# A change to a kernel

A Trainium2 kernel in raw Bass. Each change is traced through the code before it is run; then its result is given, and at the end why.

## The inputs

From the reference program:

~~~python
D_MODEL = 1024
BATCH = 1
SEQ = 512
DEPTH = 1
CHUNK = 64
POOL_WIDTH = D_MODEL // 2
POOL_GROUPS = 4
POOL_GROUP_DIM = POOL_WIDTH // POOL_GROUPS
POOL_WINDOWS = (2, 4, 8, 16)
CONV_WIDTH = D_MODEL // 2
CONV_K = 31
D_FF = 4 * D_MODEL
IN_COLS = POOL_WIDTH + 2 * CONV_WIDTH + 2 * D_MODEL
EPS = 1e-6
NSA_HEADS = 8
NSA_KV_GROUPS = 2
NSA_HPG = NSA_HEADS // NSA_KV_GROUPS
NSA_HEAD_DIM = 64
N_NSA_BRANCH = 3
CMP_LEN = 32
CMP_STRIDE = 16
CMP_HIDDEN = 128
SLC_LEN = 64
SLC_TOPK = 16
WINDOW = 512
Q_BLOCK = 128
FORCE_SCORE = 1.0e4
GLA_HEADS = 4
GLA_DK = 64
GLA_DV = 128
GLA_GATE_RANK = 16
GLA_GATE_TAU = 16.0
GLA_CHUNK = 64
ROPE_THETA = 500000.0
ROPE_DIM = NSA_HEAD_DIM // 4
D_FF_2 = (8 * D_MODEL + 3 * 256 - 1) // (3 * 256) * 256
NEG_INF = -1e30
NSA_Q_COLS = NSA_HEADS * NSA_HEAD_DIM
NSA_KV_COLS = N_NSA_BRANCH * 2 * NSA_KV_GROUPS * NSA_HEAD_DIM
NSA_GATE_COLS = NSA_HEADS * N_NSA_BRANCH
GLA_QK_COLS = GLA_HEADS * GLA_DK
GLA_V_COLS = GLA_HEADS * GLA_DV
def setup_inputs(seed=0):
    out = dict(first_inputs(seed))
    for name, value in second_inputs(seed + 1).items():
        if name != "x":
            out[name + "_2"] = value
    return out
def setup_inputs(seed=0):
    import zlib
    import numpy as np
    out = dict(_drawn_inputs(seed))
    spreads = {}
    factors = {'conv_b': 2.851,
     'conv_ln_b': 5.95,
     'norm_mix_2': 6.48,
     'cmp_pe_k_2': 8.0,
     'cmp_pe_v_2': 38.038,
     'cmp_k_w1_2': 3.97,
     'cmp_k_w2_2': 4.038,
     'gla_gate_b_2': 5.708,
     'gla_norm_2': 8.0,
     'norm_ffn_2': 17.057}
    for name, (base, spread) in spreads.items():
        noise = np.random.default_rng([zlib.crc32(name.encode()), seed]).standard_normal(out[name].shape)
        drawn = base * np.exp(spread * noise) if base else spread * noise
        out[name] = jnp.asarray(drawn.astype(out[name].dtype))
    for name, factor in factors.items():
        out[name] = (out[name] * factor).astype(out[name].dtype)
    return out
~~~

## The kernel

This version passes the check below. Parts that the changes do not touch are left out, as marked.

~~~python
import itertools
import numpy as np
import concourse.bass as bass
from concourse import mybir
from contextlib import ExitStack
P = 128
T = 512
D = 1024
KT = D // P
TT = T // P
POOL_G = 4
CONV_K = 31
# ... lines 13 to 40 left out
    def wait(self, eng, back=0):
# ... lines 42 to 75 left out
def build(nc, a, out):
    f32, f32r, bf16 = mybir.dt.float32, mybir.dt.float32r, mybir.dt.bfloat16
    ALU, ACT, AX = mybir.AluOpType, mybir.ActivationFunctionType, mybir.AxisListType
    ADD, SUB, MUL, MAX = ALU.add, ALU.subtract, ALU.mult, ALU.max
# ... lines 80 to 101 left out
    SB = 105
    SQ = [at(f"sq{i}", [T], f32, SB + 2 * i) for i in range(2)]
    HS = [at(f"h_now{i}", [T], f32, SB + 4 + 2 * i) for i in range(2)]
# ... lines 105 to 140 left out
    def S(name):
        if name not in sems:
            sems[name] = ctx.enter_context(nc.semaphore(name))
        return sems[name]
    raw_ready = [S(f"raw_ready{i}") for i in range(RING)]
    evac = [S(f"evacuated{i}") for i in range(4)]
    PH, s_at, b_at = {}, 0, 0
    for name, n, bps in [("in", 14, 2), ("pool_out", 2, 4), ("conv_out", 2, 4), ("wo", 4, 2)] + \
            [("up0", 4, 2), ("up1", 4, 2), ("down0", 4, 2), ("up2", 4, 2), ("down1", 4, 2), ("up3", 4, 2),
             ("down2", 4, 2), ("down3", 4, 2)] + \
            [("small", 1, 1), ("gla", 6, 2), ("nsa", 5, 2), ("merge_b", 4, 2), ("merge_a", 4, 2), ("branch2", 4, 4), ("wout", 4, 2),
             ("fup0", 8, 2), ("fup1", 8, 2), ("fdown0", 4, 2), ("fup2", 6, 2), ("fdown1", 4, 2), ("fdown2", 4, 2)]:
        PH[name] = (s_at, n, b_at, bps)
        s_at, b_at = s_at + n, b_at + n * bps
    N_SLABS = s_at
    BLOCKS_BEFORE = []
    for s0, n, b0, bps in PH.values():
        BLOCKS_BEFORE += [b0 + j * bps for j in range(n)]
    BLOCKS_BEFORE.append(b_at)
# ... lines 160 to 167 left out
    def evac_at(m, i=0, per=0):
        return evac[m % 4], m // 4 + 2 + i * (per // 4)
    EARLY = {PH["up0"][0] + 1: 0, PH["up0"][0] + 2: 1, PH["small"][0]: 2}
# ... lines 171 to 180 left out
    def part(t, s):
        if s == PH["small"][0]:
# ... lines 183 to 208 left out
    SQH = [SQ[0][:], SQ[1][:], KL[:, 0, :], KL[:, 1, :]]
# ... lines 210 to 213 left out
    QR, QT = at("q_raw", [4, T], f32, R1 + 66), at("q_rope", [4, T], f32, R1 + 32)
    KR, VT = at("k_rope", [2, T], f32, R1 + 74), at("v_tokens", [2, TT, P], f32, R1 + 78)
    RAWC = at("kv_cmp_raw", [2, T], f32, R1 + 82)
    RK = at("k_swapped", [2, T], f32, SB + 10)
    COS, SIN = at("cos", [T], f32, SB + 8), at("sin", [T], f32, R1 + 86)
# ... lines 219 to 252 left out
    def _(sp):
        for t in range(TT):
            sp.dma_start(XTOK[:, t, :], a["x"][0, t * P:(t + 1) * P, :]).then_inc(S(f"x_loaded{t}"), 16)
        def load(s, pieces):
            assert len(pieces) == PIECES[s]
            if s in EARLY:
                if s == PH["small"][0]:
# ... lines 260 to 262 left out
                for dst, src in pieces:
                    sp.dma_start(dst, src).then_inc(S(f"up_raw_ready{EARLY[s]}"), 16)
# ... lines 265 to 267 left out
            for dst, src in pieces:
                sp.dma_start(dst, src).then_inc(raw_ready[SLOT[s]], 16)
# ... lines 270 to 277 left out
        for c in range(CC):
# ... lines 279 to 281 left out
            if c == 1:
                for dst, src in [(RECIP[:], a["c_recip"].rearrange("p (g n) -> p g n", n=16)),
# ... lines 284 to 286 left out
                    sp.dma_start(dst, src).then_inc(S("consts_loaded"), 16)
# ... lines 288 to 303 left out
        s0 = PH["small"][0]
# ... lines 305 to 316 left out
        for j, q in enumerate((2, 3, 0, 1)):
            if j == 3:
                mk = BLOCKS_BEFORE[PH["nsa"][0]]
                sp.wait_ge(S("swap_zeroed"), 2)
                for k in (2, 4, 6, 7, 8, 9):
                    sp.wait_ge(*evac_at(mk + k))
                for swapped, x in ((RK, KR), (QT, QR)):
                    for base in (0, HD):
                        for half in (0, 8):
                            sp.dma_start(swapped[base + half:base + half + 8, :, :],
                                         x[base + 8 - half:base + 16 - half, :, :]).then_inc(S("swapped"), 16)
# ... lines 328 to 357 left out
    def _(pe):
# ... lines 359 to 369 left out
        def slab(s, hi, lo, kts=range(KT), ready=None):
            pe.wait_ge(S("lo_done"), s + 1)
            for b in range(2):
                gemm(s, BLOCKS_BEFORE[s] + b, kts, P * b, hi, lo, ready if b == 0 else None)
# ... lines 374 to 377 left out
        def first_slab(s, blocks, hi_base, lo_base):
            m = BLOCKS_BEFORE[s]
# ... lines 380 to 440 left out
        s, m = PH["in"][0] + 13, BLOCKS_BEFORE[PH["in"][0] + 13]
# ... lines 442 to 481 left out
        mean_rows(SQ[1][:], False, True).then_inc(S("mean_ready"), 1)
# ... lines 483 to 519 left out
        mean_rows(SQ[1][:], False, True).then_inc(S("mean_ready"), 1)
# ... lines 521 to 528 left out
        s0, _, m0, _ = PH["small"]
# ... lines 530 to 555 left out
        pe.wait_ge(*evac_at(m0))
# ... lines 557 to 568 left out
        def v_head(hd):
            pe.wait_ge(*evac_at(BLOCKS_BEFORE[s0 + 3] + hd))
# ... lines 571 to 592 left out
        def half(j, b):
            s = s0 + j
            m = BLOCKS_BEFORE[s] + b
# ... lines 596 to 598 left out
        def v_branch(i):
            pe.wait_ge(*evac_at(BLOCKS_BEFORE[s0 + 7] + 3 + 2 * i))
# ... lines 601 to 644 left out
        for hd in range(GLA_H):
# ... lines 646 to 650 left out
        for hd in range(GLA_H):
# ... lines 652 to 654 left out
        pe.wait_ge(*evac_at(BLOCKS_BEFORE[s0 + 11] + 1))
# ... lines 656 to 664 left out
        def gate_part(x, first, last):
            s = s0 + 12 + x // 2
            m, b = BLOCKS_BEFORE[s] + x % 2, x % 2
# ... lines 668 to 694 left out
        for t in range(TT):
            for q in range(4):
                o = P * t + 32 * q
                for g in range(2):
                    mm = nc.tensor.matmul(banks[g][:, o:o + N_CMP], QR[64 * g:64 * g + 64, q, t * P:(t + 1) * P],
# ... lines 700 to 712 left out
        def gate_matmuls(first, last):
            for x in range(first, last):
# ... lines 715 to 718 left out
                if x % 24 == 0:
                    if bl < 2:
                        for b in range(mM - 4, mM):
                            if b % 4 == bl:
                                pe.wait_ge(*evac_at(b))
                    else:
                        pe.wait_ge(*evac_at(m - 2))
# ... lines 726 to 730 left out
        def scores(step):
# ... lines 732 to 737 left out
            if t:
                for g in range(2):
                    rows = slice(64 * g, 64 * g + 64)
                    nc.tensor.matmul(banks[g][:, 0:w], QT[rows, q, w:w + P], KR[rows, i, 0:w], start=False, stop=False)
            for g in range(2):
                rows = slice(64 * g, 64 * g + 64)
                nc.tensor.matmul(banks[g][:, w:w + P], QT[rows, q, w:w + P], KR[rows, i, w:w + P],
# ... lines 745 to 769 left out
        pe.wait_ge(S("ropes_ready"), 6)
# ... lines 771 to 773 left out
        for b in range(mM - 4, mM):
            if b % 4 >= 2:
                pe.wait_ge(*evac_at(b))
# ... lines 777 to 790 left out
        for bl in (6, 7):
            pe.wait_ge(*evac_at(mM + bl))
# ... lines 793 to 805 left out
        mean_rows(SQ[1][:], False, True).then_inc(S("mean_ready"), 1)
# ... lines 807 to 826 left out
        for t in range(TT):
            mm = nc.tensor.matmul(M[3][:, t:t + 1], SQ[1][:, t * P:(t + 1) * P], INV[1024][:, 0:1], start=False, stop=t == TT - 1)
        mm.then_inc(S("mean_ready"), 1)
        out_tile(2)
        pe.wait_ge(*evac_at(b0 + KT - 1))
# ... lines 832 to 836 left out
    def _(act):
        act.dma_start(SETUP[:], a["setup"].rearrange("p (n c) -> p n c", c=P)).then_inc(S("setup_loaded"), 16)
        root = Count(S("root_ready"))
        def split_hi(s):
            if s < N_SLABS:
                act.wait_ge(*raw_full(s))
                if s in PREV:
                    act.wait_ge(S("block_full"), BLOCKS_BEFORE[PREV[s] + 1])
# ... lines 845 to 851 left out
        def run(name, evacuate, lo_slab=0, slabs=None):
# ... lines 853 to 855 left out
            for i in range(n // 2):
                for j in range(2):
                    s = s0 + 2 * i + j + 1
                    if s == PH["small"][0]:
# ... lines 860 to 889 left out
        for c in range(CC):
# ... lines 891 to 894 left out
            if c >= 2:
                act.wait_ge(*evac_at(m - 5))
# ... lines 897 to 929 left out
        for c in range(CC):
# ... lines 931 to 933 left out
            nc.scalar.activation(SQ[c % 2][:], CV[:, c, :], ACT.Tanh, scale=0.5).then_inc(S("ln_tanh"), 1)
# ... lines 935 to 941 left out
        for k in range(KT):
            act.wait_ge(S("merged_ready"), k + 1)
            nc.scalar.activation(HHI[:, k, :], HS[k % 2][:], ACT.Copy, scale=0.5).then_inc(S("hhi_ready"), 1)
# ... lines 945 to 947 left out
        for k in range(KT):
# ... lines 949 to 958 left out
            nc.scalar.activation(SQ[k % 2][:], G[m % 4][:], ACT.Square).then_inc(S("wo_squared"), 1)
# ... lines 960 to 973 left out
        def up_evac(ch):
            def evacuate(j, m, i):
                r = ch * KT + j + 4 * i
                act.wait_ge(*evac_at(m, i, 4))
# ... lines 978 to 986 left out
        def last_square(base):
            def evacuate(j, m, i):
                act.wait_ge(*evac_at(m, i, 4))
                act.wait_ge(S("sq_added"), base + max(j, 1) + 4 * i)
                nc.scalar.activation(SQ[j % 2][:], Y[:, j + 4 * i, :], ACT.Square).then_inc(S("ysq_ready"), 1)
# ... lines 992 to 1006 left out
        split_hi(PH["small"][0] + 2)
# ... lines 1008 to 1015 left out
        s0, _, m0, _ = PH["small"]
        A_, same = nc.scalar.activation, Count(S("scalar_step"))
        def split(j):
            split_hi(s0 + j)
        def copy_out(m, dst, func=ACT.Copy, **kw):
            full(m)
            A_(dst, G[m % 4][:], func, **kw).then_inc(evac[m % 4], 1)
# ... lines 1023 to 1025 left out
        for j in range(2):
            act.wait_ge(read[2 + j], 1)
            same.inc(A_(SQ[j][:], QL[:, j, :], ACT.Abs))
        act.wait_ge(S("ones_ready"), 1)
        for j in range(2):
            same.wait(act, 1)
            same.inc(A_(SQ[j][:], SQ[j][:], ACT.Exp, scale=-1.0))
        for j in range(2):
            same.wait(act, 1 - j)
            A_(HS[j][:], SQ[j][:], ACT.Ln, bias=ONEB[:]).then_inc(S("softplus_ready"), 1)
        split(4)
        act.wait_ge(*evac_at(m0 + 3))
        act.wait_ge(*evac_at(m0 + 4))
        for hd in range(2):
            copy_out(m0 + 5 + hd, VS[hd][:])
        split(5)
        def v_out(hd):
            act.wait_ge(S("v_T"), hd + 1)
            A_(VG[:, :, hd, :], M[hd][:].rearrange("p (c d) -> p c d", d=P), ACT.Copy).then_inc(read[hd], 1)
        for hd in range(2):
            v_out(hd)
        for hd in range(2):
            copy_out(m0 + 7 + hd, VS[hd][:])
        split(6)
        def r_out(hd):
            full(m0 + 9 + hd)
            A_(RG[:, hd, :], G[(m0 + 9 + hd) % 4][:], ACT.Tanh, scale=0.5).then_inc(S("r_tanh"), 1)
        def level(l):
            for j in range(2):
                act.wait_ge(S("dd_ready"), 2 * l + j + 1)
                same.inc(A_(HS[j][:], HS[j][:], ACT.Abs))
                same.wait(act)
                if l:
                    act.wait_ge(S("ql_ready"), 2 * l - 1 + j)
                    act.wait_ge(S("kl_ready"), 2 * l - 1 + j)
                A_(SQ[j][:], HS[j][:], ACT.Exp, scale=-1.0 / 16).then_inc(S("decay_ready"), 1)
        mk = BLOCKS_BEFORE[s0 + 7]
        dests = [RAWC[:, 0, :], RAWC[:, 1, :], KR[:, 0, :], VS[0][:], KR[:, 1, :], VS[1][:]] + [QR[:, q, :] for q in range(4)]
        r_out(0)
        r_out(1)
        level(0)
        v_out(2)
        v_out(3)
        split(7)
        r_out(2)
        level(1)
        r_out(3)
        split(8)
        for k in range(7):
            copy_out(mk + k, dests[k], scale=1.0 if k < 6 else HD ** -0.5)
            if k % 2:
                split(9 + k // 2)
            for i in range(2):
                if k == 4 + 2 * i:
                    act.wait_ge(S("vb_T"), i + 1)
                    A_(VT[:, i, :, :], M[0][:].rearrange("p (c d) -> p c d", d=P), ACT.Copy).then_inc(read[0], 1)
            if k < LEVELS - 2:
                level(k + 2)
            elif k == LEVELS - 2:
                for j in range(2):
                    act.wait_ge(S("dd_ready"), 2 * LEVELS + j + 1)
                    same.inc(A_(HS[j][:], HS[j][:], ACT.Abs))
                    same.wait(act)
                    act.wait_ge(S("ql_ready"), 2 * LEVELS - 1 + j)
                    act.wait_ge(S("kl_ready"), 2 * LEVELS - 1 + j)
                    A_(SQ[j][:], HS[j][:], ACT.Exp, scale=-1.0 / 16).then_inc(S("decay_ready"), 1)
        for j in range(2):
            act.wait_ge(S("kl_ready"), 2 * LEVELS + 1 + j)
            A_(SQ[j][:], CUM[:, j, :], ACT.Exp, scale=1.0 / 16).then_inc(S("q_decay"), 1)
            A_(EL[:, j, :], CUM[:, j, P - 1:T:P], ACT.Exp, scale=1.0 / 16).then_inc(S("chunk_decay"), 1)
        def q_out(k):
            copy_out(mk + k, dests[k], scale=HD ** -0.5)
        def gate_out(x):
            m = BLOCKS_BEFORE[s0 + 12] + x
            copy_out(m, GT[:, KT + (x + 4) % KT, :], ACT.Tanh, scale=0.5)
        q_out(7)
        split(12)
        for j in range(2):
            act.wait_ge(S("k_T"), j + 1)
            A_(KTOK[:, :, j * P:(j + 1) * P], M[j][:].rearrange("p (c d) -> p c d", d=P), ACT.Copy).then_inc(read[j], 1)
        q_out(8)
        q_out(9)
        split(13)
        act.wait_ge(S("gla_out_full"), 4)
        for hd in range(GLA_H):
            A_(OSB[:, hd, :], M[hd][:], ACT.Copy).then_inc(read[hd], 1)
        for hd in range(GLA_H):
            act.wait_ge(read[hd], (13, 12, 12, 12)[hd])
            A_(SQH[hd], OSB[:, hd, :], ACT.Square).then_inc(S("gla_sq_ready"), 1)
        act.wait_ge(S("gla_mean"), GLA_H)
        A_(RS4[:], M[0][:], ACT.Sqrt, bias=EPSB[:]).then_inc(read[0], 1)
        split(14)
        A_(TMP16[:, 0:1], EPSB[:], ACT.Tanh)
# ... lines 1119 to 1126 stand in the diff
        act.wait_ge(S("hidden_T"), 1)
        A_(HXT[:].rearrange("p k n -> p (k n)"), M[3][:, 0:P], ACT.Copy).then_inc(read[3], 1)
        act.wait_ge(S("ob_lo_ready"), 4)
        gate_out(4)
        gate_out(5)
        split(16)
        for g in range(2):
            act.wait_ge(read[2 + g], 15)
            x = PC[:, :, 4 * g:4 * g + 4, :]
            A_(x, x, ACT.Exp).then_inc(S("cmp_probs"), 1)
        for p in range(2):
            act.wait_ge(S("probs_T_full"), 2 * (p + 1))
            A_(PCT[p][:], M[p][:].rearrange("p (c d) -> p c d", d=P), ACT.Copy).then_inc(read[p], 1)
        gate_out(6)
        gate_out(7)
        sM, _, mM, _ = PH["merge_a"]
        def a_out(bl):
            full(mM + bl)
            A_(GT[:, bl, :], G[bl % 2][:], ACT.Tanh, scale=0.5).then_inc(evac[(mM + bl) % 4], 1)
        def probs(step):
            t, q = step // 8, step % 4
            w = (t + 1) * P
            for g in range(2):
                act.wait_ge(S("neg_ready"), 2 * step + g + 1)
                if step >= 2:
                    act.wait_ge(S("probs_T_full"), 2 * step + 1 + g)
                A_(PB[q % 2][:, g, 0:w], SCORE[step % 2][g][:, 0:w], ACT.Exp, bias=NG[q % 2][:, g:g + 1],
                   accum_out=SUM[q % 2][:, g:g + 1]).then_inc(S("exp_done"), 1)
        def scale_probs(step):
            t, q = step // 8, step % 4
            act.wait_ge(S("factor_ready"), step + 1)
            for g in range(2):
                x = PB[q % 2][:, g, 0:(t + 1) * P]
                A_(x, x, ACT.Copy, scale=FS[q % 2][:, g:g + 1]).then_inc(S("probs_scaled"), 1)
        def oa_hi(t):
            act.wait_ge(S("pv_done"), 8 * t + 8)
            A_(OAHI[:, :, t * P:(t + 1) * P], M[3][:].rearrange("p (q n) -> p q n", n=P), ACT.Copy).then_inc(S("oa_hi_ready"), 1)
        probs(0)
        probs(1)
        scale_probs(0)
        for step in range(STEPS):
            if step + 1 < STEPS:
                scale_probs(step + 1)
            if step and step % 8 == 0:
                oa_hi(step // 8 - 1)
            if step + 2 < STEPS:
                probs(step + 2)
            if step == 0:
                split_hi(sM + 1)
            for bl in range(8):
                if step == BLOCK_STEP[bl] + 1:
                    a_out(bl)
                    if bl % 2:
                        split_hi(sM + bl // 2 + 2)
        oa_hi(TT - 1)
        for bl in range(8):
            if BLOCK_STEP[bl] + 1 >= STEPS:
                a_out(bl)
        s0 = PH["branch2"][0]
        for k in range(KT):
            if k % 2 == 0:
                split_hi(s0 + k // 2 + 1)
            act.wait_ge(S("merged_ready"), KT + k + 1)
            A_(HHI[:, k, :], HS[k % 2][:], ACT.Copy, scale=0.5).then_inc(S("hhi_ready"), 1)
        def x_square(base):
            def evacuate(j, m, i):
                act.wait_ge(*evac_at(m, i, 4))
                act.wait_ge(S("sq_added"), base + max(j, 1) + 4 * i)
                A_(SQ[j % 2][:], XT[:, j + 4 * i, :], ACT.Square).then_inc(S("ysq_ready"), 1)
            return evacuate
        s0, _, b0, _ = PH["wout"]
        last = x_square(2 * KT)
        for k in range(KT):
            if k % 2 == 0:
                split_hi(s0 + k // 2 + 1)
            if k == KT - 1:
                A_(TMP16[:, 0:1], EPSB[:], ACT.Sqrt)
                split_hi(s0 + 5)
            act.wait_ge(*evac_at(b0 + k))
            A_(NHI[:, k, :], XT[:, k, :], ACT.Copy, scale=col("norm_ffn_2", k)).then_inc(S("ffn_in_hi"), 1)
# ... lines 1207 to 1210 left out
        def gate_up(name, ch):
            s0, n, b0, _ = PH[name]
            for i in range(n // 2):
                for j in range(2):
                    if s0 + j + 2 * i > PH["fup0"][0]:
                        split_hi(s0 + j + 1 + 2 * i)
                    for b in range(2):
                        m = b0 + 2 * j + b
                        act.wait_ge(*evac_at(m, i, 4))
                        if j == 0:
                            A_(SQ[b][:], HS[b][:], ACT.Tanh, scale=0.5).then_inc(S("ffn_tanh"), 1)
# ... lines 1222 to 1247 left out
    def _(dve):
        V = nc.vector
# ... lines 1250 to 1263 left out
        def residual(gain, factor):
            for k in range(KT):
                V.scalar_tensor_tensor(Y[:, k, :], Y[:, k, :], col(gain, k), factor[:], MUL, MUL).then_inc(S("y_scaled"), 1)
                if k:
                    dve.wait_ge(S("y_scaled"), scaled[0] + k)
                    V.tensor_tensor(XT[:, k - 1, :], XT[:, k - 1, :], Y[:, k - 1, :], ADD).then_inc(S("x_ready"), 1)
            dve.wait_ge(S("y_scaled"), scaled[0] + KT)
            V.tensor_tensor(XT[:, KT - 1, :], XT[:, KT - 1, :], Y[:, KT - 1, :], ADD).then_inc(S("x_ready"), 1)
            scaled[0] += KT
        scaled = [0]
        def run(name, evacuate, lo_slab=0, slabs=None):
# ... lines 1275 to 1277 left out
            for i in range(n // 2):
                for j in range(2):
                    s = s0 + j + 1 + 2 * i
                    if s == PH["small"][0]:
# ... lines 1282 to 1330 left out
        def weave(n, *channels):
            while n and any(taps_done[c] < CONV_K for c in channels):
                for c in channels:
# ... lines 1334 to 1337 left out
                    if k == 0:
                        dve.wait_ge(*evac_at(2 * c))
                        ins = V.tensor_scalar(y, x, w, col("conv_b", c), MUL, ADD)
                    else:
                        dve.wait_ge(S("vector_step"), tap_at[c])
                        ins = V.scalar_tensor_tensor(y, x, w, y, MUL, ADD)
# ... lines 1344 to 1349 left out
        def glu(c):
            m = 2 * c
            dve.wait_ge(*evac_at(m + 1))
            V.scalar_tensor_tensor(VP[:, c, 30:30 + T], SG[c % 2][:], 1.0, G[m % 4][:], ADD, MUL).then_inc(evac[m % 4], 1)
# ... lines 1354 to 1401 left out
        def gated(name, k, side):
# ... lines 1403 to 1405 left out
            V.scalar_tensor_tensor(gt, gt, 1.0, G[m % 4][:], ADD, MUL).then_inc(evac[m % 4], 1)
# ... lines 1407 to 1413 left out
        for c in range(CC):
            step.wait(dve, CC - 1 - c)
            V.tensor_scalar(CV[:, c, :], CV[:, c, :], col("conv_ln_g", c), col("conv_ln_b", c), MUL, ADD).then_inc(S("ln_ready"), 1)
# ... lines 1417 to 1419 left out
        for c in range(CC):
            dve.wait_ge(S("ln_tanh"), c + 1)
            V.scalar_tensor_tensor(CV[:, c, :], SQ[c % 2][:], 1.0, CV[:, c, :], ADD, MUL).then_inc(S("silu_ready"), 1)
# ... lines 1423 to 1433 left out
        def merged_lo(k):
            dve.wait_ge(S("hhi_ready"), KT + k + 1)
            V.scalar_tensor_tensor(HLO[:, k, :], HS[k % 2][:], 0.5, f(HHI[:, k, :]), MUL, SUB).then_inc(S("hlo_ready"), 1)
# ... lines 1437 to 1443 left out
        def merge(name, hi_base, scale):
            s0, n, b0, bps = PH[name]
            for i in range(n // 2):
                for j in range(2):
                    split_lo(s0 + j + 1 + 2 * i)
                    for q in range(2):
                        k = 2 * j + q
                        for side in range(2):
# ... lines 1452 to 1454 left out
                            V.scalar_tensor_tensor(gt, gt, 1.0, G[m % 4][:], ADD, MUL).then_inc(evac[m % 4], 1)
                    for q in range(2):
                        k = 2 * j + q
                        dve.wait_ge(S("hhi_ready"), hi_base + k + 1 + 4 * i)
                        V.scalar_tensor_tensor(HLO[:, k + 4 * i, :], HS[k % 2][:], scale, f(HHI[:, k + 4 * i, :]), MUL, SUB).then_inc(S("hlo_ready"), 1)
# ... lines 1460 to 1470 left out
        dve.wait_ge(*evac_at(mw + KT - 1))
        for k in range(KT):
            V.scalar_tensor_tensor(Y[:, k, :], Y[:, k, :], col("norm_mix_post", k), M[1][:], MUL, MUL).then_inc(S("y_scaled"), 1)
            if k:
                dve.wait_ge(S("y_scaled"), k)
                V.tensor_tensor(XT[:, k - 1, :], XT[:, k - 1, :], Y[:, k - 1, :], ADD).then_inc(S("x_ready"), 1)
        dve.wait_ge(S("y_scaled"), KT)
        V.tensor_tensor(XT[:, KT - 1, :], XT[:, KT - 1, :], Y[:, KT - 1, :], ADD).then_inc(S("x_ready"), 1)
# ... lines 1479 to 1492 left out
        def add_block(j, m, i):
            full(m, i, 4)
            y = Y[:, j + 4 * i, :]
            V.tensor_tensor(y, y, G[m % 4][:], ADD).then_inc(evac[m % 4], 1)
# ... lines 1497 to 1512 left out
        s0, _, m0, _ = PH["small"]
        split_lo(s0 + 2)
        dve.wait_ge(S("mlp_rstd"), 2)
        def scaled_out(m, dst, by=1.0):
            full(m)
            V.scalar_tensor_tensor(dst, G[m % 4][:], by, RSTD[:], MUL, MUL).then_inc(evac[m % 4], 1)
# ... lines 1519 to 1521 left out
        for j in range(2):
            scaled_out(m0 + 1 + j, QG[:, j, :], GLA_DK ** -0.5)
        for k in range(KT):
            dve.wait_ge(S("hhi_ready"), 3 * KT + k + 1)
            V.tensor_tensor(HLO[:, k, :], HN[:, k, :], f(HHI[:, k, :]), SUB).then_inc(S("hlo_ready"), 1)
        split_lo(s0 + 3)
        def split(j):
            split_lo(s0 + j)
        def chunks(ap, n=P):
            return ap.rearrange("p (c n) -> p c n", n=n)
        dve.wait_ge(read[1], 1)
        V.tensor_scalar(GATES[:], GTH[:], 0.5, 0.5, MUL, ADD).then_inc(S("gates_ready"), 1)
        dve.wait_ge(S("masks_small"), 1)
        for j in range(2):
            dve.wait_ge(S("decay_in"), j + 1)
            V.tensor_scalar(QL[:, j, :], M[2 + j][:], col("gla_gate_b_2", j), None, ADD).then_inc(read[2 + j], 1)
        for j in range(2):
            scaled_out(m0 + 3 + j, KG[:, j, :])
        dve.wait_ge(S("gla_consts"), 32)
        for j in range(2):
            dve.wait_ge(S("softplus_ready"), j + 1)
            step.inc(V.scalar_tensor_tensor(QL[:, j, :], QL[:, j, :], 0.0, HS[j][:], ALU.min, SUB))
            step.wait(dve)
            V.tensor_tensor_scan(CUM[:, j, :], RESET[:], QL[:, j, :], 0.0, MUL, ADD).then_inc(S("cum_ready"), 1)
        for j in range(4, 7):
            split(j)
        def r_gate(hd):
            m = m0 + 9 + hd
            dve.wait_ge(S("r_tanh"), hd + 1)
            V.scalar_tensor_tensor(RG[:, hd, :], RG[:, hd, :], 1.0, G[m % 4][:], ADD, MUL).then_inc(evac[m % 4], 1)
        def distance(l):
            n = P >> l if l < LEVELS else P
            at_ = n // 2 - 1 if l < LEVELS else P - 1
            for j in range(2):
                dve.wait_ge(S("cum_ready"), 2)
                if l:
                    dve.wait_ge(S("decay_ready"), 2 * l - 1 + j)
                c = chunks(CUM[:, j, :], n)
                V.tensor_tensor(chunks(HS[j][:], n), c, c[:, :, at_:at_ + 1].broadcast_to([P, T // n, n]), SUB).then_inc(S("dd_ready"), 1)
        def decayed_q(l):
            for j in range(2):
                dve.wait_ge(S("decay_ready"), 2 * l + j + 1)
                if l >= 2:
                    dve.wait_ge(S("level_full"), 4 * (l - 1))
                V.tensor_tensor(QLS[l % 2][:, j, :], QG[:, j, :], SQ[j][:], MUL).then_inc(S("ql_ready"), 1)
        def pick(l):
            for hd in range(GLA_H):
                dve.wait_ge(S("level_full"), 4 * l + hd + 1)
                V.copy_predicated(chunks(A[:, hd, :]), LEVM[:, l:l + 1, :].broadcast_to([P, TT, P]), chunks(M[hd][:])).then_inc(read[hd], 1)
        r_gate(0)
        r_gate(1)
        distance(0)
        split(7)
        decayed_q(0)
        distance(1)
        r_gate(2)
        decayed_q(1)
        distance(2)
        r_gate(3)
        dve.wait_ge(S("attn_zero"), 1)
        for k in range(8):
            if k % 2 == 0:
                split(8 + k // 2)
            pick(k)
            if k + 2 < LEVELS:
                decayed_q(k + 2)
            if k + 3 <= LEVELS:
                distance(k + 3)
        for j in range(2):
            dve.wait_ge(S("q_decay"), j + 1)
            V.tensor_tensor(QL[:, j, :], QG[:, j, :], SQ[j][:], MUL).then_inc(S("ql_ready"), 1)
        split(12)
        dve.wait_ge(S("chunk_decay"), 2)
        for j in range(2):
            dve.wait_ge(S("update_full"), j + 1)
            u = M[2 + j]
            step.inc(V.tensor_copy(ST[:, j, 0, :], u[:, 0:P]))
            step.wait(dve)
            step.inc(V.scalar_tensor_tensor(ST[:, j, 1, :], ST[:, j, 0, :], EL[:, j, 1:2], u[:, P:2 * P], MUL, ADD))
            step.wait(dve)
# ... lines 1602 to 1607 stand in the diff
        split(14)
        for hd in range(GLA_H):
            b = (hd + 1) % 4
            dve.wait_ge(S("gla_rstd_full"), hd + 1)
# ... lines 1612 to 1630 stand in the diff
        dve.wait_ge(S("blocks_zero"), 1)
        for g in range(2):
            for q in range(4):
                ins = V.tensor_scalar(VBD[32 * q:32 * q + 32, g, HD * q:HD * q + HD], M[1][0:32, HD * g:HD * g + HD], 0.5, None, MUL)
        ins.then_inc(read[1], 1)
        for hd in range(GLA_H):
            dve.wait_ge(S("ob_hi_ready"), hd + 1)
            V.scalar_tensor_tensor(OBLO[:, hd, :], OSB[:, hd, :], 0.5, f(OBHI[:, hd, :]), MUL, SUB).then_inc(S("ob_lo_ready"), 1)
        for g in range(2):
            x = M[2 + g][:].rearrange("p (t h n) -> p t h n", h=4, n=32)
            mx = MXC[:, 16 * g:16 * g + 16].rearrange("p (t h) -> p t h", h=4)
            dve.wait_ge(S("cmp_scores"), g + 1)
            step.inc(V.reduce_max(mx, x, AX.X))
            step.wait(dve)
            step.inc(V.tensor_scalar(mx, mx, -1e29, None, MAX))
            step.wait(dve)
            V.tensor_tensor(PC[:, :, 4 * g:4 * g + 4, :], x, mx.unsqueeze(3).broadcast_to([P, TT, 4, 32]), SUB).then_inc(read[2 + g], 1)
        for g in range(2):
            sm = SMC[:, 16 * g:16 * g + 16].rearrange("p (t h) -> p t h", h=4)
            dve.wait_ge(S("cmp_probs"), g + 1)
            step.inc(V.reduce_sum(sm, PC[:, :, 4 * g:4 * g + 4, :], AX.X))
            step.wait(dve)
            step.inc(V.tensor_scalar(sm, sm, 1e-30, None, MAX))
            step.wait(dve)
            step.inc(V.reciprocal(sm, sm))
            step.wait(dve)
            step.inc(V.tensor_tensor(FC[:].rearrange("p (t h) -> p t h", h=HEADS)[:, :, 4 * g:4 * g + 4], sm,
                                     GATES[:, :, 12 * g:12 * g + 12:3], MUL))
        for g in range(2):
            x = PC[:, :, 4 * g:4 * g + 4, :]
            step.wait(dve, 1 - g)
            V.tensor_tensor(x, x, FC[:].rearrange("p (t h) -> p t h", h=HEADS)[:, :, 4 * g:4 * g + 4].unsqueeze(3).broadcast_to([P, TT, 4, 32]),
                            MUL).then_inc(S("cmp_scaled"), 1)
        split(16)
        def row_max(s):
            w = (s // 8 + 1) * P
            for g in range(2):
                dve.wait_ge(S("scores_full"), 2 * s + g + 1)
                V.reduce_max(NG[s % 2][:, g:g + 1], SCORE[s % 2][g][:, 0:w], AX.X, negate=True).then_inc(S("neg_ready"), 1)
        def probs_copy(s, g):
            w = (s // 8 + 1) * P
            dve.wait_ge(S("probs_T_full"), 4 + 2 * s + g + 1)
            V.tensor_copy(PT[g][:, 0:w], M[2][:, 0:w]).then_inc(read[2], 1)
        def factor(s):
            t, i, q = s // 8, s % 8 // 4, s % 4
            dve.wait_ge(S("exp_done"), 2 * s + 2)
            step.inc(V.reciprocal(FS[q % 2][:], SUM[q % 2][:]))
            step.wait(dve)
            V.tensor_tensor(FS[q % 2][:], FS[q % 2][:], GATES[:, t, 3 * q + 1 + i:24:12], MUL).then_inc(S("factor_ready"), 1)
        def oa_lo(t):
            dve.wait_ge(S("oa_hi_ready"), t + 1)
            cols = slice(t * P, (t + 1) * P)
            V.tensor_tensor(OALO[:, :, cols], M[3][:].rearrange("p (q n) -> p q n", n=P), f(OAHI[:, :, cols]), SUB).then_inc(S("oa_lo_ready"), 1)
        row_max(0)
        row_max(1)
        factor(0)
        for s in range(STEPS):
            probs_copy(s, 0)
            if s + 1 < STEPS:
                factor(s + 1)
            if s and s % 8 == 0:
                oa_lo(s // 8 - 1)
            probs_copy(s, 1)
            if s + 2 < STEPS:
                row_max(s + 2)
        oa_lo(TT - 1)
        dve.wait_ge(S("lo_done"), PH["branch2"][0] + 1)
        merge("branch2", 4 * KT, 0.5)
        def add_to_x(j, m, i):
            full(m, i, 4)
            x = XT[:, j + 4 * i, :]
            V.tensor_tensor(x, x, G[m % 4][:], ADD).then_inc(evac[m % 4], 1)
        def ffn_in_lo(k):
            dve.wait_ge(S("ffn_in_hi"), k + 1)
            V.scalar_tensor_tensor(NLO[:, k, :], XT[:, k, :], col("norm_ffn_2", k), f(NHI[:, k, :]), MUL, SUB).then_inc(S("ffn_in_lo"), 1)
        s0, _, b0, _ = PH["wout"]
        for k in range(KT):
            if k % 2 == 0:
                split_lo(s0 + k // 2 + 1)
            if k == KT - 1:
# ... lines 1711 to 1719 left out
        def gate_up(name, ch):
            s0, n, b0, _ = PH[name]
            for i in range(n // 2):
                for j in range(2):
                    if s0 + j + 2 * i > PH["fup0"][0]:
                        split_lo(s0 + j + 1 + 2 * i)
                    for b in range(2):
                        m = b0 + 2 * j + b
                        full(m, i, 4)
                        if j == 0:
                            V.tensor_tensor(HS[b][:], G[m % 4][:], RSTD[:], MUL).then_inc(evac[m % 4], 1)
                            dve.wait_ge(S("ffn_tanh"), KT * ch + b + 1 + 2 * i)
                            fstep.inc(V.scalar_tensor_tensor(HS[b][:], SQ[b][:], 1.0, HS[b][:], ADD, MUL))
                            fstep.wait(dve)
                            fstep.inc(V.tensor_tensor(HS[b][:], HS[b][:], RSTD[:], MUL))
                        else:
# ... lines 1736 to 1738 left out
                            V.tensor_tensor(FG[b][:], HS[b][:], G[m % 4][:], MUL).then_inc(evac[m % 4], 1)
# ... lines 1740 to 1753 left out
        dve.wait_ge(*evac_at(b0 + KT - 1))
# ... lines 1755 to 1762 left out
                            RSTD_TOK[:].unsqueeze(2).broadcast_to([P, TT, P]), MUL).then_inc(S("out_ready"), 1)
    @block.gpsimd
    def _(pool):
        Q = nc.gpsimd
        Q.memset(VP[:, :, 0:30], 0.0).then_inc(S("pads_ready"), 1)
        gstep = Count(S("gpsimd_step"))
        def window_sum(g):
            pool.wait_ge(*evac_at(2 * CC + g))
            src = UP[g % 2]
            for l in range(g + 1):
                sh, lo = 1 << l, (2 << l) - 1
                dst = S2[l % 2]
                if l:
                    gstep.wait(pool)
                elif g:
                    pool.wait_ge(S("pooled_ready"), g)
                ins = Q.tensor_tensor(dst[:, lo:16 + T], src[:, lo:16 + T], src[:, lo - sh:16 + T - sh], ADD)
                if l < g:
                    gstep.inc(ins)
                else:
                    ins.then_inc(S("window_summed"), 1)
                src = dst
        pool.wait_ge(S("hi_done"), 1)
        for k in range(KT):
            ins = Q.tensor_tensor(lo_of(0)[:, k, :], raw_of(0)[:, k, :], f(hi_of(0)[:, k, :]), SUB)
        ins.then_inc(S("lo_done"), 1)
        pool.wait_ge(S("hlo_ready"), KT)
        for i in range(2):
            Q.memset(UP[i][:, 0:16], 0.0).then_inc(S("pads_ready"), 1)
        for g in range(POOL_G):
            window_sum(g)
        def merge_sum(name, base, lo_base):
            s0, n, b0, bps = PH[name]
            for i in range(n // 2):
                for k in range(4):
                    m = b0 + 2 * k + 1
                    pool.wait_ge(*evac_at(m, i, 8))
                    pool.wait_ge(*evac_at(m - 1, i, 8))
                    pool.wait_ge(S("hlo_ready"), lo_base + k - 1 + 4 * i)
                    Q.tensor_tensor(HS[k % 2][:], GT[:, k + 4 * i, :], GT[:, KT + k + 4 * i, :], ADD).then_inc(S("merged_ready"), 1)
        for k in range(KT):
            pool.wait_ge(*evac_at(PH["pool_out"][2] + k))
            pool.wait_ge(*evac_at(PH["conv_out"][2] + k))
            if k >= 2:
                pool.wait_ge(S("hlo_ready"), KT + k - 1)
            Q.tensor_tensor(HS[k % 2][:], GT[:, k, :], GT[:, KT + k, :], ADD).then_inc(S("merged_ready"), 1)
        def add_squares(n, mean_at, ready):
            pool.wait_ge(S("mean_ready"), mean_at)
            Q.memset(SQA[:], 0.0).then_inc(S("sq_added"), 1)
            for j in range(KT - 1):
                pool.wait_ge(*ready(j))
                pool.wait_ge(S("sq_added"), KT * n + 1 + j)
                Q.tensor_tensor(SQA[:], SQA[:], SQ[j % 2][:], ADD).then_inc(S("sq_added"), 1)
        b0 = PH["wo"][2]
        add_squares(0, 1, lambda j: evac_at(b0 + j))
        add_squares(1, 3, lambda j: (S("ysq_ready"), j + 1))
        pool.wait_ge(S("block_full"), PH["small"][2])
        pool.dma_start(LEV32[:], a["c_level"].rearrange("p (l t) -> p l t", t=P)).then_inc(S("gla_consts"), 16)
        pool.dma_start(RESET[:], a["c_reset"]).then_inc(S("gla_consts"), 16)
        pool.dma_start(SIN[:], a["c_sin"]).then_inc(S("rope_loaded"), 16)
        pool.wait_ge(S("gla_consts"), 32)
        Q.tensor_copy(LEVM[:], LEV32[:]).then_inc(S("masks_small"), 1)
        Q.memset(ONEB[:], 1.0).then_inc(S("ones_ready"), 1)
        pool.wait_ge(S("block_full"), BLOCKS_BEFORE[PH["small"][0] + 3])
        Q.memset(A[:], 0.0).then_inc(S("attn_zero"), 1)
        pool.wait_ge(S("mean_ready"), 5)
        pool.dma_start(COS[:], a["c_cos"]).then_inc(S("rope_loaded"), 16)
        def decayed_k(l, at_):
            for j in range(2):
                pool.wait_ge(S("decay_ready"), at_ + j + 1)
                if l >= 2:
                    pool.wait_ge(S("level_full"), 4 * (l - 1))
                Q.tensor_tensor(KLS[l % 2][:, j, :], KG[:, j, :], SQ[j][:], MUL).then_inc(S("kl_ready"), 1)
        for l in range(LEVELS + 1):
            decayed_k(l, 2 * l)
        pool.wait_ge(S("level_full"), 4 * LEVELS)
        for i, n in enumerate(("cmp_k_w1_2", "cmp_v_w1_2")):
            pool.dma_start(W1[i][:], a[n][0].rearrange("(j p) h -> p j h", p=P)).then_inc(S("cmp_loaded"), 16)
        pool.wait_ge(S("gla_out_full"), GLA_H)
        for i, n in enumerate(("cmp_k_w2_2", "cmp_v_w2_2")):
# ... lines 1843 to 1855 stand in the diff
                rows = slice(64 * g, 64 * g + 64)
                sub = RAWC[rows, kv, :].rearrange("p (n j h) -> p h j n", j=8, h=2)
                for h in range(2):
                    pe_cols = (PE_COLS if g == h else PES)[rows, kv, :]
                    for jj in range(2):
                        gstep.wait(pool)
                        gstep.inc(Q.tensor_tensor(ZP[64 * h:64 * h + 64, kv, 8 * jj:8 * jj + 8, 32 * g:32 * g + N_CMP],
                                              sub[:, h, :, jj:jj + N_CMP],
# ... lines 1864 to 1876 stand in the diff
            pool.wait_ge(S("hi_done"), s + 1)
            pool.wait_ge(S("lo_done"), s)
            for k in range(0, KT, 2):
                ins = Q.tensor_tensor(lo_of(s)[:, k:k + 2, :], raw_of(s)[:, k:k + 2, :], f(hi_of(s)[:, k:k + 2, :]), SUB)
            ins.then_inc(S("lo_done"), 1)
        for j in range(1, 5):
            merge_split_lo(sM + j)
        merge_sum("branch2", KT, H2 + KT)
        add_squares(2, 5, lambda j: (S("ysq_ready"), KT + j + 1))
        add_squares(3, 6, lambda j: (S("ysq_ready"), 2 * KT + j + 1))
    ctx.close()
_CONSTS = constants()
_OUT = (1, T, D)
def kernel(**inputs):
    import concourse.bacc as _bacc
    from concourse import mybir as _mybir
    from concourse.bass_utils import run_bass_kernel_spmd as _run
    nc = _bacc.Bacc("TRN2", target_bir_lowering=False, num_devices=1)
    arrays = {name: np.ascontiguousarray(v) for name, v in inputs.items()}
    rows = np.concatenate([np.asarray(inputs[name]).reshape(-1, P) for name, _ in ROWS])
    conv_rows = np.asarray(inputs["conv_w"])[0].reshape(CONV_K * CC, P)
    setup = np.zeros((P, 3, P), np.float32)
    setup[:, 0], setup[:len(rows), 1], setup[:len(conv_rows), 2] = np.eye(P), rows, conv_rows
    arrays["setup"] = setup.reshape(P, -1)
    arrays.update(_CONSTS)
    aps = {}
    for name, v in arrays.items():
        aps[name] = nc.dram_tensor(f"in_{name}", v.shape, _mybir.dt.from_np(v.dtype), kind="ExternalInput").ap()
    out = nc.dram_tensor("out", _OUT, _mybir.dt.float32, kind="ExternalOutput").ap()
    build(nc, aps, out)
    r = _run(nc, [{f"in_{name}": v for name, v in arrays.items()}], core_ids=[0])
    return r.results[0]["out"]
~~~

## The check

Each version is built for the chip and then run in the instruction-level simulator with its race detector on. The run must end, and the outputs must be finite and agree with the reference within bounds. A version can fail by a data race, a semaphore race, a deadlock, NaN or inf, wrong values, a read of memory that it has not written, or a refusal by the build. The simulator fills memory that was never written with NaN and refuses most reads of bytes that still belong to an earlier tile. The race detector takes semaphore waits and drains, with what follows from them, as order. Queue order serves between TensorE's matmuls and transposes, except in the row-tile case below; on another engine it does not order a compute instruction's write after an earlier compute instruction's read, whatever the distance. It also counts as data races, when nothing orders them, two engines on one PSUM bank and 32-partition quadrant, reads included; two matmuls from different row tiles of one tiling mode into one bank and quadrant; and two Pool instructions in which different Q7 cores both read or both write the same 16 partitions, the cores being counted from each operand's start partition. A wait on an engine's compute instruction covers its earlier compute instructions. Most reads of SBUF or PSUM bytes last written under another tensor's name are refused, padding included.

## Change 1, to the kernel above

~~~diff
--- before.py
+++ after.py
@@ -1119,8 +1119,7 @@
         for hd in range(GLA_H):
             act.wait_ge(S("ob_ready"), hd + 1)
             A_(OBHI[:, hd, :], OSB[:, hd, :], ACT.Copy, scale=0.5).then_inc(S("ob_hi_ready"), 1)
-        for x in range(4):
-            gate_out(x)
+            gate_out(hd)
         split(15)
         act.wait_ge(S("hidden_full"), 1)
         A_(HT[:], M[2][:, 0:P], ACT.Tanh, scale=0.5).then_inc(S("hidden_tanh"), 1)
@@ -1602,6 +1601,16 @@
             V.scalar_tensor_tensor(ST[:, j, 2, :], ST[:, j, 1, :], EL[:, j, 2:3], u[:, 2 * P:3 * P], MUL, ADD).then_inc(read[2 + j], 1)
         split(13)
         step.inc(V.memset(ONE32[:], 1.0 / 32))
+        def rope(n):
+            dst, swapped = (KR[:, n, :], RK[:, n, :]) if n < 2 else (QT[:, n - 2, :], QT[:, n - 2, :])
+            V.tensor_tensor(swapped, swapped, SIN[:], MUL).then_inc(S("sin_ready"), 1)
+            dve.wait_ge(S("cos_ready"), n + 1)
+            dve.wait_ge(S("sin_ready"), n + 1)
+            V.tensor_tensor(dst, swapped, HS[n % 2][:], ADD).then_inc(S("ropes_ready"), 1)
+        dve.wait_ge(S("rope_loaded"), 32)
+        dve.wait_ge(S("swapped"), 16 * 8)
+        for n in range(2):
+            rope(n)
         dve.wait_ge(read[0], 14)
         step.wait(dve)
         V.reciprocal(RS4[:], RS4[:]).then_inc(S("gla_rstd"), 1)
@@ -1612,19 +1621,13 @@
             V.scalar_tensor_tensor(OSB[:, hd, :], OSB[:, hd, :], col("gla_norm_2"), M[b][:], MUL, MUL).then_inc(read[b], 1)
             dve.wait_ge(read[b], (15, 13, 13, 13)[b])
             V.tensor_tensor(OSB[:, hd, :], OSB[:, hd, :], RG[:, hd, :], MUL).then_inc(S("ob_ready"), 1)
-        dve.wait_ge(S("rope_loaded"), 32)
-        dve.wait_ge(S("swapped"), 16 * 8)
-        for n in range(6):
-            dst, swapped = (KR[:, n, :], RK[:, n, :]) if n < 2 else (QT[:, n - 2, :], QT[:, n - 2, :])
-            if n >= 2:
-                dve.wait_ge(S("ropes_ready"), n - 1)
-            V.tensor_tensor(SQ[n % 2][:], swapped, SIN[:], MUL).then_inc(S("sin_ready"), 1)
-            dve.wait_ge(S("cos_ready"), n + 1)
-            dve.wait_ge(S("sin_ready"), n + 1)
-            V.tensor_tensor(dst, SQ[n % 2][:], HS[n % 2][:], ADD).then_inc(S("ropes_ready"), 1)
+        rope(2)
+        rope(3)
         split(15)
+        rope(4)
         dve.wait_ge(S("hidden_tanh"), 1)
         V.scalar_tensor_tensor(HX[:], HT[:], 1.0, M[2][:, 0:P], ADD, MUL).then_inc(read[2], 1)
+        rope(5)
         dve.wait_ge(S("kc_full"), 1)
         V.tensor_scalar(KC[:, 0:N_CMP], M[0][:, 0:N_CMP], 0.5, None, MUL).then_inc(read[0], 1)
         dve.wait_ge(S("vc_full"), 1)
@@ -1843,13 +1846,23 @@
             pool.dma_start(W2[i][:], a[n][0]).then_inc(S("cmp_loaded"), 16)
         Q.memset(RK[:], 0.0).then_inc(S("swap_zeroed"), 1)
         Q.memset(QT[:], 0.0).then_inc(S("swap_zeroed"), 1)
+        mk = BLOCKS_BEFORE[PH["small"][0] + 7]
+        pool.wait_ge(S("rope_loaded"), 32)
+        def cos_part(n):
+            x = KR[:, n, :] if n < 2 else QR[:, n - 2, :]
+            pool.wait_ge(*evac_at(mk + (2, 4, 6, 7, 8, 9)[n]))
+            if n >= 2:
+                pool.wait_ge(S("ropes_ready"), n - 1)
+            Q.tensor_tensor(HS[n % 2][:], x, COS[:], MUL).then_inc(S("cos_ready"), 1)
+        for n in range(2):
+            cos_part(n)
+        pool.wait_ge(S("cos_ready"), 2)
         pe0 = ROW0["cmp_pe_k_2"]
         PE_COLS = PV[:, pe0:pe0 + 32].rearrange("p (k j) -> p k j", j=16)
         for i in range(2):
             gstep.inc(Q.tensor_copy(PES[64 * i:64 * i + 64], PE_COLS[64 - 64 * i:128 - 64 * i]))
             gstep.wait(pool)
         gstep.inc(Q.memset(ZP[:].rearrange("p k j (g n) -> p (k j g) n", n=32)[:, :, N_CMP:32], 0.0))
-        mk = BLOCKS_BEFORE[PH["small"][0] + 7]
         for kv in range(2):
             pool.wait_ge(*evac_at(mk + kv))
             for g in range(2):
@@ -1864,13 +1877,8 @@
                                               pe_cols[:, 8 * jj:8 * jj + 8].unsqueeze(2).broadcast_to([64, 8, N_CMP]), ADD))
         assert gstep.n == WINDOWS_DONE
         gstep.wait(pool)
-        pool.wait_ge(S("rope_loaded"), 32)
-        for n in range(6):
-            x = KR[:, n, :] if n < 2 else QR[:, n - 2, :]
-            pool.wait_ge(*evac_at(mk + (2, 4, 6, 7, 8, 9)[n]))
-            if n >= 2:
-                pool.wait_ge(S("ropes_ready"), n - 1)
-            Q.tensor_tensor(HS[n % 2][:], x, COS[:], MUL).then_inc(S("cos_ready"), 1)
+        for n in range(2, 6):
+            cos_part(n)
         Q.memset(VBD[:], 0.0).then_inc(S("blocks_zero"), 1)
         sM = PH["merge_a"][0]
         def merge_split_lo(s):
~~~

### Trace

**1. The diff, in order.**
- ACT: `gate_out(0..3)` moves inside the `OBHI` loop. Touches GT[:, KT+4..KT+7], G banks, `evac`, `ob_hi_ready`.
- DVE: a new `rope(n)` multiplies by SIN in place (RK or QT) instead of into SQ. `rope(0)` and `rope(1)` run after `split(13)`, before the wait on `read[0]` 14.
- DVE: the old six-trip rope loop goes. `rope(2)` and `rope(3)` precede `split(15)`, `rope(4)` follows it, `rope(5)` follows the HX write. The `ropes_ready` wait on DVE for n >= 2 is dropped.
- Pool: `mk`, the wait for `rope_loaded` and `cos_part` move up. `cos_part(0)` and `cos_part(1)` run before the PES copies, with a wait for `cos_ready` 2.
- Pool: `cos_part(2..5)` replace the old loop after the windows.

**2. ACT interleave, counts.** Gate x has block m0+23+x, since small, gla and nsa hold 1+12+10 blocks. mk is m0+13, so gate x reuses the G bank of mk+6+x. Those four, mk+6..mk+9, are copied out by ACT itself before `split(13)`. ACT's `evac` increments keep the order of x, so each count has its old meaning.

**3. Can ACT now block DVE's ob loop?** DVE's trip hd waits `gla_rstd_full` hd+1, which PE raises, and its own `read[b]`. It does not wait for `ob_hi_ready`. ACT at `gate_out(0)` waits only for the PE block. A cycle would need one of gate blocks 0 to 2 to wait, directly or through another engine, for an `ob_hi_ready` that ACT now raises after that block's `gate_out`. The PE lines around `gate_part` are left out, and no printed line shows such a wait. OBHI is the output branch's operand, while the gates come from normalised activations.

**4. Does GT[:, KT+4..7] cover something still being read?** Formerly these writes followed `ob_ready` 4; now `gate_out(0)` follows `ob_ready` 1. RG[:, hd] is read by the multiply that raises `ob_ready` hd+1, so an alias slot for slot would be covered per trip. The wait for `ob_lo_ready` 4 still stands ahead of `gate_out(4)`, which writes GT[:, KT]. The addresses of GT, RG and OSB are left out, so this remains a residual risk.

**5. `rope(0)`, data.** DVE waits `swapped` 128. The SP loop issues 2 tensors x 2 bases x 2 halves = 8 DMAs, and 8 x 16 = 128, so only full completion meets it. Those DMAs follow SP's wait for `swap_zeroed` 2, which orders Pool's memsets of RK and QT before them and hence before DVE. The rows no DMA fills hold zero, written under the same names. The product goes into RK[:, 0], then `sin_ready` 1 is awaited, and the sum reads RK[:, 0] and HS[0] and writes KR[:, 0].

**6. KR[:, 0] write against reads.** The swap DMAs read KR, and `swapped` 128 closes that. Pool's `cos_part(0)` reads KR[:, 0], and `cos_ready` 1 closes that. The window sums read RAWC, and compressed scores read QR. PE's scores that read KR come after `pe.wait_ge(S("ropes_ready"), 6)`. No early reader appears.

**7. Could waiting for `swapped` before `split(14)` deadlock?**
- SP reaches the swaps at j = 3, right at the top of that trip, with three earlier trips finished.
- By the q order (2, 3, 0, 1) and GT's rotation, those trips load slabs s0+12..s0+14. Loading s0+14 can need only the release of a slab before it, at most s0+13. DVE has done `split(13)` by then.
- The swaps need `evac_at(mk+9)`, from ACT's `q_out(9)`, before ACT's `split(13)`.
- `swap_zeroed` needs Pool past `gla_out_full` 4. PE needs ST, QL and A for that, all made before this point on DVE.
- `cos_ready` 1 and 2 need `rope_loaded` 32 and evacuations mk+2 and mk+4.

None of these needs `split(14)` or the reciprocal of RS4. The chain has no cycle.

**8. HS at the earlier `cos_part`.** HS[0] and HS[1] were last read by ACT's decay exponentials. Pool passed `decay_ready` 2*LEVELS+2 inside `decayed_k(LEVELS)`, and the wait covers those reads. `cos_part(2)` waits `ropes_ready` 1, so `rope(0)` has read HS[0]. `cos_part(3)` waits 2, `cos_part(4)` waits 3, and `cos_part(5)` waits 4. Each names rope n-2.

**9. Later trips.** `rope(2)` takes QT[:, 0] in place. Its second instruction waits `sin_ready` 3 before it rewrites the same bytes, which orders both the read after write and the write after write. The Trainium skill (VectorE: DVE Perf Modes) warns that the drain does not make a same-engine read after write safe; the semaphore wait does. The dropped `ropes_ready` wait protected SQ[n % 2] from reuse; each trip now has its own RK or QT row, so it has no object. `rope(5)` needs `cos_ready` 6, which needs `ropes_ready` 4 from `rope(3)`, earlier on DVE.

**10. SQ.** ACT's squares write SQH, which includes SQ[0] and SQ[1], about when `rope(0)` runs. Would the rope spoil them? The old destination would have; the new code writes no SQ at all. That closes it.

**11. Pool cores.** `cos_part(1)` reads KR from partition 0, so core 4 reads partitions 64 to 79. The PES copy with i = 0 reads PE_COLS from partition 64, so core 0 reads that group. Unordered, these would count as a race. The Trainium skill (GPSIMD Engine Reference) says consecutive Pool instructions are no barrier between the cores. The line `pool.wait_ge(S("cos_ready"), 2)` stands between them and covers both cos products. At the other end, `gstep.wait(pool)` after the windows precedes `cos_part(2)`. No `gstep` increment moved in number, so the `WINDOWS_DONE` assert holds.

**12. Deferred `rope(4)` and `rope(5)`.** `rope(4)` follows `split(15)`, so `lo_done` for that slab no longer implies it; `read[2]` from HX no longer implies `rope(5)`. Both ropes still use SIN, HS and QT. Writers ordered only through HX would be ACT's HXT copy and the KC write after `kc_full`. Their addresses are left out; under the printed names none is SIN, HS or QT. Pool's VBD memset follows `cos_part(5)`, as before relative to the cos products. `blocks_zero` therefore waits on `rope(3)` only, and DVE reaches its VBD writes after `rope(5)`: no cycle. The later DVE `step.wait` after `reduce_max` covers `rope(5)` before PC is written.

**13. Legality.** The ropes are f32 SBUF operands on all 128 partitions, with no PSUM on either engine. `RK[:, n, :]` in place is an exact overlap. The `step` count is untouched by `rope`.

**14. Weighing.** No fault follows from the printed lines. The riskiest new access is Pool's early `cos_part(1)` beside the PES copies, closed by the wait for `cos_ready` 2. Next is the in-place product on RK while SP had been writing it, closed by `swapped` 128. What remains open is aliasing of GT[:, KT+4..7], and of HXT or KC, at addresses left out. The forecast is a pass.

Verdict before the run: it passes the check (chance of passing: 83 in 100).

### Result

The version passed the check.

## Why change 1 passed

A near version failed with a data race:

~~~text
RaceCondition: Serialization hazard (Pool instruction with Q7 core 4 reading SBUF partitions 64-79 then Pool instruction with Q7 core 0 reading SBUF partitions 64-79): the earlier instruction is Pool instruction #81 and engine Pool is only synchronized with Pool instructions through #73 when the current instruction issues; two Q7 cores both reading, or both writing, the same 16 SBUF partitions at the same time can corrupt data and hang the Pool engine (seen on trn2 hardware). Make the Pool engine wait for the earlier instruction's completion before it issues the current one.
Earlier instruction:
[cut]
~~~

From that version to this one:

~~~diff
--- before.py
+++ after.py
@@ -1857,4 +1857,5 @@
         for n in range(2):
             cos_part(n)
+        pool.wait_ge(S("cos_ready"), 2)
         pe0 = ROW0["cmp_pe_k_2"]
         PE_COLS = PV[:, pe0:pe0 + 32].rearrange("p (k j) -> p k j", j=16)
~~~

The place that could most easily break is Pool's early pair of cosine products. `cos_part(1)` reads `KR[:, 1, :]` and `COS[:]` from partition 0, so core 4 reads partitions 64-79. The next Pool instruction is the PES copy with i = 0. It reads `PE_COLS[64 - 64 * i:128 - 64 * i]`, which starts at partition 64, so core 0 reads partitions 64-79.

The rule comes from the check and the message: two cores may not both read the same 16 partitions unordered, even in different buffers. The GPSIMD Engine Reference adds that consecutive Pool instructions are no barrier between cores.

The near version differs only by lacking `pool.wait_ge(S("cos_ready"), 2)`. Its message names core 4 then core 0 reading 64-79, with Pool synchronized only through #73 while the earlier instruction is #81. That one is likely `cos_part(1)`; the message as cut does not name the line. The added wait covers both products.

In the kernel before the change, the cosine loop stood after the windows and their `gstep.wait(pool)`. Only memsets, which read nothing, stood directly before the PES copies, and the earlier `decayed_k` reads were behind the wait for `gla_out_full` at `GLA_H`: the output needs DVE's `QL`, which follows ACT's `q_decay`, and that follows `kl_ready` up to `2 * LEVELS + 2`, the last of `decayed_k(LEVELS)`.

The DVE side holds because `swapped` reaches 8 x 16 = 128 before the first in-place product, and `sin_ready` n+1 orders each product before its sum.

The trace in hindsight. The forecast was right. Step 11 decided it: it named the core 4 and core 0 reads of partitions 64-79 and the wait that orders them, just what the near version's run showed. Step 3 rested on unprinted PE lines, step 7 on a guess at which slabs SP loads in its first three trips, and steps 4 and 12 on unprinted addresses. The pass settles those doubts for the checker: no deadlock arose, and no race or wrong value came from the earlier GT writes or the later ropes. It says nothing of a chip run, which was not run.

To carry over. When full-height Pool instructions are moved next to one whose operand starts at partition 64, recount the Q7 cores from each operand's start partition, reads included, and look for a Pool wait that covers the earlier instruction, or an explicit drain, between them.
